# A change to a kernel

A Trainium2 kernel in Tile for eight cores. Each change is traced through the code before it is run; then its result is given, and at the end why.

## The inputs

From the reference program:

~~~python
D_MODEL = 1024
BATCH = 1
SEQ = 512
DEPTH = 2
N_MEM = 256
HEAD_DIM = 64
ROPE_DIM = HEAD_DIM // 4
ROPE_THETA = 500000.0
RMS_EPS = 1e-6
N_TOK_HEADS = 12
N_MEM_HEADS = 4
MIX_WIDTH = (N_TOK_HEADS + N_MEM_HEADS) * HEAD_DIM
MEM_Q = N_MEM_HEADS * HEAD_DIM
D_FF = ((8 * D_MODEL // 3 + 255) // 256) * 256
Q_BLOCK = 128
DSA_KV_RANK = 128
DSA_NOPE = HEAD_DIM - ROPE_DIM
IDX_HEADS = 8
IDX_DIM = 64
DSA_TOPK_MAX = 256
DSA_COLS = [N_TOK_HEADS * HEAD_DIM, DSA_KV_RANK, ROPE_DIM,
            IDX_HEADS * IDX_DIM, IDX_DIM, IDX_HEADS, MEM_Q]
NSA_GROUPS = 2
NSA_HPG = N_TOK_HEADS // NSA_GROUPS
CMP_LEN = 32
CMP_STRIDE = 16
CMP_HIDDEN = 128
SLC_LEN = 64
SLC_TOP_MAX = 16
WIN = 512
NSA_Q_BLOCK = 64
FORCE_SCORE = 1e9
NSA_KV = NSA_GROUPS * HEAD_DIM
NSA_COLS = [N_TOK_HEADS * HEAD_DIM, NSA_KV, NSA_KV, NSA_KV, NSA_KV, NSA_KV, NSA_KV,
            N_TOK_HEADS * 3, MEM_Q]
N_A = (DEPTH + 1) // 2
N_B = DEPTH // 2
kernel_name = "hybrid_dsa_nsa_memory_trunk"
def setup_float32(seed: int = 0) -> dict:
    key = jax.random.key(0)
    ks = jax.random.split(key, 24)
    def w(k, shape, fan_in):
        return jax.random.normal(k, shape, jnp.float32) * fan_in ** -0.5
    def gain(k, shape):
        return 1.0 + 0.02 * jax.random.normal(k, shape, jnp.float32)
    return {
        "x": jax.random.normal(ks[0], (BATCH, SEQ, D_MODEL), jnp.float32),
        "mem": jax.random.normal(ks[1], (BATCH, N_MEM, D_MODEL), jnp.float32),
        "attn_norm": gain(ks[2], (DEPTH, D_MODEL)),
        "mem_norm": gain(ks[3], (DEPTH, D_MODEL)),
        "ffn_norm": gain(ks[4], (DEPTH, D_MODEL)),
        "final_norm": gain(ks[5], (D_MODEL,)),
        "dsa_w_in": w(ks[6], (N_A, D_MODEL, sum(DSA_COLS)), D_MODEL),
        "dsa_ckv_norm": gain(ks[7], (N_A, DSA_KV_RANK)),
        "dsa_w_uk": w(ks[8], (N_A, DSA_KV_RANK, DSA_NOPE), DSA_KV_RANK),
        "dsa_w_uv": w(ks[9], (N_A, DSA_KV_RANK, HEAD_DIM), DSA_KV_RANK),
        "nsa_w_in": w(ks[10], (N_B, D_MODEL, sum(NSA_COLS)), D_MODEL),
        "nsa_cmp_pos_k": 0.1 * jax.random.normal(ks[11], (N_B, CMP_LEN, HEAD_DIM), jnp.float32),
        "nsa_cmp_pos_v": 0.1 * jax.random.normal(ks[12], (N_B, CMP_LEN, HEAD_DIM), jnp.float32),
        "nsa_cmp_k_w1": w(ks[13], (N_B, CMP_LEN * HEAD_DIM, CMP_HIDDEN), CMP_LEN * HEAD_DIM),
        "nsa_cmp_k_w2": w(ks[14], (N_B, CMP_HIDDEN, HEAD_DIM), CMP_HIDDEN),
        "nsa_cmp_v_w1": w(ks[15], (N_B, CMP_LEN * HEAD_DIM, CMP_HIDDEN), CMP_LEN * HEAD_DIM),
        "nsa_cmp_v_w2": w(ks[16], (N_B, CMP_HIDDEN, HEAD_DIM), CMP_HIDDEN),
        "mem_w_kv": w(ks[17], (DEPTH, D_MODEL, 2 * MEM_Q), D_MODEL),
        "w_o": w(ks[18], (DEPTH, MIX_WIDTH, D_MODEL), MIX_WIDTH),
        "ffn_w_in": w(ks[19], (DEPTH, D_MODEL, 2 * D_FF), D_MODEL),
        "ffn_w_down": w(ks[20], (DEPTH, D_FF, D_MODEL), D_FF),
    }
def setup_float32(seed=0):
    import zlib
    import numpy as np
    out = dict(_drawn_inputs(seed))
    spreads = {}
    factors = {'attn_norm': 2.761,
     'mem_norm': 8.0,
     'ffn_norm': 2.759,
     'final_norm': 7.303,
     'dsa_ckv_norm': 8.0,
     'nsa_cmp_pos_k': 8.0,
     'nsa_cmp_pos_v': 8.0}
    for name, (base, spread) in spreads.items():
        noise = np.random.default_rng([zlib.crc32(name.encode()), seed]).standard_normal(out[name].shape)
        drawn = base * np.exp(spread * noise) if base else spread * noise
        out[name] = __import__('jax').numpy.asarray(drawn.astype(out[name].dtype))
    for name, factor in factors.items():
        out[name] = (out[name] * factor).astype(out[name].dtype)
    return out
def setup_inputs():
    return {k: jnp.asarray(v).astype(jnp.bfloat16) for k, v in setup_float32(0).items()}
~~~

## The kernel

This version passes the check below. Parts that the changes do not touch are left out, as marked.

~~~python
import math
import numpy as np
import ml_dtypes
from concourse import mybir
import concourse.bass as bass
from concourse.kernels.custom_comms.mesh import tile_mesh_allgather_device, tile_mesh_alltoall_device
F32 = mybir.dt.float32
BF = mybir.dt.bfloat16
H16 = mybir.dt.float16
ACT = mybir.ActivationFunctionType
ALU = mybir.AluOpType
AX = mybir.AxisListType
# ... lines 13 to 29 left out
        for half in range(2):
# ... lines 31 to 50 left out
def kernel(tc, ins, outs):
    nc = tc.nc
    V, S, P, T, Y = nc.vector, nc.scalar, nc.gpsimd, nc.tensor, nc.sync
# ... lines 54 to 57 left out
    d_tabT = nc.inline_tensor(n_tabT, name="tabT")
    d_rot = nc.inline_tensor(n_rot, name="rot")
    d_idf = nc.inline_tensor(eye, name="idf")
    rows = np.arange(768)
# ... lines 62 to 67 left out
    with tc.sbuf_pool(name="sb", bufs=1) as sb, tc.sbuf_pool(name="rot", bufs=2) as rot, tc.sbuf_pool(name="rot3", bufs=3) as rot3, \
# ... lines 69 to 72 left out
        def po(shape, dt=F32):
            return ps1.tile(shape, dt, name="o", tag="o")
        def px(shape, dt=F32):
            return ps1.tile(shape, dt, name="x", tag="x")
        def pt(shape, dt=F32):
            return ptile("t", shape, dt)
        def pS():
            return ptile("S", [128, 2, 512], F32)
        def sbt(name, shape, dt=F32, tag=None):
            return sb.tile(shape, dt, name=name, tag=tag or name)
        warm = sbt("warm", [1, 2])
        V.memset(warm[:], 0.0)
        S.activation(out=warm[:], in_=warm[:], func=ACT.Exp)
# ... lines 86 to 92 left out
        S.dma_start(out=idf[:], in_=d_idf[:])
        load_x(Y, 0)
        S.dma_start(out=gall[0:16, :], in_=ins["attn_norm"].rearrange("a (k p) -> (a k) p", p=128))
# ... lines 96 to 101 left out
        S.dma_start(out=tab2[:], in_=d_tab[bass.ds(pid, 1)].rearrange("o u c -> (o u) c"))
# ... lines 103 to 124 left out
        tabT = sbt("tabT", [128, 2, 64])
# ... lines 126 to 129 left out
        V.tensor_copy(out=idb[:], in_=idf[:])
        idh = sbt("idh", [128, 128], H16)
        V.tensor_copy(out=idh[:], in_=idf[:])
# ... lines 133 to 139 left out
        V.tensor_tensor(out=istk[:], in0=idf[:, 0:64], in1=idf[:, 64:128], op=ALU.add)
        i2 = sbt("i2", [64, 128], H16)
        for half in range(2):
# ... lines 143 to 163 left out
        V.tensor_copy(out=gT[:, 0:16], in_=gps[:])
# ... lines 165 to 167 left out
        V.tensor_tensor(out=xgf[:], in0=xps[:], in1=gbc(0, 64), op=ALU.mult)
        xhl = sbt("xhl", [128, 8, 128], BF)
        S.copy(out=xhl[:, :, 0:64], in_=xgf[:])
        V.tensor_tensor(out=xhl[:, :, 64:128], in0=xgf[:], in1=xhl[:, :, 0:64], op=ALU.subtract)
        ss0 = sbt("ss0", [64, 1])
        junk = sbt("junk", [128, 1024], BF)
        S.activation(out=junk[0:64, :], in_=xt[:], func=ACT.Square, accum_out=ss0[:])
        V.tensor_scalar(out=ss0[:], in0=ss0[:], scalar1=1.0 / 1024, scalar2=EPS, op0=ALU.mult, op1=ALU.add)
# ... lines 176 to 178 left out
        V.tensor_scalar(out=rs8[:], in0=rs0[0:64, :], scalar1=0.125, scalar2=None, op0=ALU.mult)
        xT = sbt("xT0", [128, 8, 64], F32, "xr0")
        S.copy(out=xT[:], in_=xps[:])
        x16 = sbt("x16", [128, 8, 64], H16)
        V.tensor_copy(out=x16[:], in_=xgf[:])
# ... lines 184 to 194 left out
        V.tensor_scalar(out=c1[:], in0=c1[:], scalar1=rs0[:], scalar2=None, op0=ALU.mult)
# ... lines 196 to 198 left out
        S.copy(out=ks[:, 0], in_=kin_)
        V.tensor_tensor(out=ks[:, 1], in0=kin_, in1=ks[:, 0], op=ALU.subtract)
# ... lines 201 to 204 left out
        V.tensor_copy(out=kiT[:], in_=kps[:].rearrange("p a t -> p (a t)"))
# ... lines 206 to 209 left out
        S.copy(out=gT[:, 16:56], in_=gps2[:, 16:56])
# ... lines 211 to 231 left out
        V.tensor_scalar(out=sg[:], in0=c1[:, 208:216], scalar1=0.0, scalar2=2.0, op0=ALU.is_ge, op1=ALU.mult)
        V.tensor_scalar(out=sg[:], in0=sg[:], scalar1=-1.0, scalar2=None, op0=ALU.add)
        wabs = sbt("wabs", [64, 8])
        V.scalar_tensor_tensor(out=wabs[:], in0=c1[:, 208:216], scalar=8 ** -0.5 * 64 ** -0.5, in1=sg[:], op0=ALU.mult, op1=ALU.mult)
        V.tensor_scalar(out=wabs[:], in0=wabs[:], scalar1=rs0[:], scalar2=None, op0=ALU.mult)
# ... lines 237 to 242 left out
        V.tensor_tensor(out=qi[:], in0=qi[:], in1=wabs[:].unsqueeze(2).to_broadcast([64, 8, 64]), op=ALU.mult)
        qs = sbt("qs", [64, 8, 2, 64], H16)
        S.copy(out=qs[:, :, 0, :], in_=qi[:])
        V.tensor_tensor(out=qs[:, :, 1, :], in0=qi[:], in1=qs[:, :, 0, :], op=ALU.subtract)
# ... lines 247 to 250 left out
        S.copy(out=qiT[:], in_=qps[:].rearrange("p h d -> p (h d)"))
# ... lines 252 to 254 left out
        for half in range(2):
# ... lines 256 to 258 left out
        V.tensor_tensor(out=Wd[:], in0=istk[:].unsqueeze(1).to_broadcast([128, 4, 64]), in1=wsel[:].unsqueeze(2).to_broadcast([128, 4, 64]), op=ALU.mult)
        ss2 = sbt("ss2", [64, 1])
        S.activation(out=junk[0:64, 0:128], in_=c1[:, 0:128], func=ACT.Square, accum_out=ss2[:])
        rs2 = sbt("rs2", [64, 1])
        V.tensor_scalar(out=rs2[:], in0=ss2[:], scalar1=1.0 / 128, scalar2=EPS, op0=ALU.mult, op1=ALU.add)
        rsqrt(rs2[:], rs2[:], 1)
        ckn = sbt("ckn", [64, 128], H16)
        V.scalar_tensor_tensor(out=ckn[:], in0=c1[:, 0:128], scalar=rs2[:], in1=gck[:], op0=ALU.mult, op1=ALU.mult)
# ... lines 267 to 269 left out
        S.copy(out=ckT[:], in_=cps[:])
# ... lines 271 to 273 left out
        V.tensor_copy(out=kv16[:, 16:128], in_=kvp[:])
# ... lines 275 to 278 left out
        S.copy(out=pay[:], in_=kvt[:])
# ... lines 280 to 285 left out
        S.copy(out=kvm[:], in_=mq[:])
        kvmA = sbt("kvmA", [128, 8, 256], H16)
        tile_mesh_allgather_device(tc, kvmA[:], kvm[:], "R p f -> S p R f", replica_groups=GROUPS)
        cb = sbt("cb", [64, 512])
        V.tensor_scalar(out=cb[:], in0=posr2[0:64, 0:512], scalar1=tab[:, 32:33], scalar2=NEG, op0=ALU.is_gt, op1=ALU.mult)
        cb2 = sbt("cb2", [128, 256])
        V.tensor_scalar(out=cb2[:], in0=posr2[:, 0:256], scalar1=tab2[:, 33:34], scalar2=NEG, op0=ALU.is_gt, op1=ALU.mult)
# ... lines 293 to 300 left out
            r = rot3.tile([128, 2, 512], H16, name="R%d" % hp, tag="npT" if hp % 2 else "npp")
# ... lines 302 to 305 left out
        for half in range(2):
# ... lines 307 to 311 left out
        for half in range(2):
# ... lines 313 to 319 left out
        S.copy(out=sp1[:], in_=sps[:])
# ... lines 321 to 335 left out
        S.activation(out=q16[:, 0:512], in_=p3[0:64, 0, :], func=ACT.Identity, scale=rs8[:])
        S.activation(out=q16[:, 512:1024], in_=p3[0:64, 1, :], func=ACT.Identity, scale=rs8[:])
# ... lines 338 to 343 left out
        S.copy(out=qT[:], in_=qtp[:].rearrange("d h t -> d t h"))
# ... lines 345 to 353 left out
        def f_scores(tile):
            tile["sp"] = pS()
            tile["scores"](tile["sp"])
        def f_reduce(tile):
            subs, n, nr, sp = tile["subs"], len(tile["subs"]), tile["rows"], tile["sp"]
            mn = rot3.tile([128, 2, 2], F32, name="amn")
            nk = subs[0][1]
            V.tensor_reduce(out=mn[0:nr, :, 0:n], in_=sp[0:nr, :, 0:n * nk].rearrange("p s (m k) -> p s m k", m=n), axis=AX.X, op=ALU.max, negate=True)
            tile["mn"] = mn
        def f_exp(tile):
            nr, sp, mn = tile["rows"], tile["sp"], tile["mn"]
            pp = rot3.tile([128, 2, 512], H16, name="npp", tag="npp")
            ls = rot3.tile([128, 2, 2], F32, name="als")
            for s in range(2):
                for m, (off, nk) in enumerate(tile["subs"]):
                    S.activation(out=pp[0:nr, s, off:off + nk], in_=sp[0:nr, s, off:off + nk], func=ACT.Exp, bias=mn[0:nr, s, m:m + 1], accum_out=ls[0:nr, s, m:m + 1])
            tile["pp"], tile["ls"] = pp, ls
        def f_diag(tile):
            n, nr, ls = len(tile["subs"]), tile["rows"], tile["ls"]
            rl = rot3.tile([128, 2, 2], F32, name="arl")
            V.reciprocal(out=rl[0:nr, :, 0:n], in_=ls[0:nr, :, 0:n])
            D = rot3.tile([128, 2, 2, 128], H16, name="nD", tag="nD")
            gate = tile.get("gate")
            for s in range(2):
                for m in range(n):
                    if gate is not None:
                        V.tensor_scalar(out=D[0:nr, s, m, 0:nr], in0=idh[0:nr, 0:nr], scalar1=rl[0:nr, s, m:m + 1], scalar2=gate[:, s, m:m + 1], op0=ALU.mult, op1=ALU.mult)
                    elif s or tile.get("shadow"):
                        S.activation(out=D[0:nr, s, m, 0:nr], in_=idh[0:nr, 0:nr], func=ACT.Copy, scale=rl[0:nr, s, m:m + 1])
                    else:
                        V.tensor_scalar(out=D[0:nr, s, m, 0:nr], in0=idh[0:nr, 0:nr], scalar1=rl[0:nr, s, m:m + 1], scalar2=None, op0=ALU.mult)
            tile["D"] = D
        def f_T(tile):
            pp, D, nr = tile["pp"], tile["D"], tile["rows"]
            tile["tp"] = []
            for s in range(2):
                tp = pt([128, 4, 128])
                nb = 0
                for m, (off, nk) in enumerate(tile["subs"]):
                    for b in range(nk // 128):
                        T.matmul(tp[:, nb, 0:nr], lhsT=pp[0:nr, s, off + 128 * b:off + 128 * b + 128], rhs=D[0:nr, s, m, 0:nr], start=True, stop=True)
                        nb += 1
                tile["tp"].append((tp, nb))
        def f_copy(tile):
            nr = tile["rows"]
            pT = rot3.tile([128, 2, 4, 128], H16, name="npT", tag="npT")
            for s, (tp, nb) in enumerate(tile["tp"]):
                (S.copy if s or tile.get("shadow") else V.tensor_copy)(out=pT[:, s, 0:nb, 0:nr], in_=tp[:, 0:nb, 0:nr])
            tile["pT"] = pT
        def f_pv(tile):
            tile["pv"](tile["pT"])
        def stage_a(tile):
            f_scores(tile)
            f_reduce(tile)
            f_exp(tile)
            f_diag(tile)
        def stage_b(tile):
            f_T(tile)
            f_copy(tile)
            f_pv(tile)
# ... lines 414 to 418 left out
                if "before" in tile:
                    tile["before"]()
# ... lines 421 to 425 left out
        def mem_tile(l, qmv, oT, vm):
            b0 = 64 * l
            if l:
                qm = qmv
            else:
                mt = pt([128, 4, 64], H16)
                for h in range(4):
                    T.transpose(mt[b0:b0 + 64, h, :], qmv[:, 64 * h:64 * h + 64], idh[0:64, 0:64])
                qm = sbt("qm%d" % l, [128, 4, 64], H16)
                S.copy(out=qm[b0:b0 + 64], in_=mt[b0:b0 + 64])
            def scores(sp):
                for h in range(4):
                    c = 64 * (h % 2)
                    T.matmul(sp[c:c + 64, h // 2, 0:256], lhsT=qm[b0:b0 + 64, h, :], rhs=kvmA[b0:b0 + 64, h, :], start=True, stop=True)
            def pv(pT):
                op = pt([128, 2, 128])
                for pr in range(2):
                    for c in range(2):
                        T.matmul(op[:, pr, :], lhsT=vm[:, c, 2 * pr:2 * pr + 2, :].rearrange("p a d -> p (a d)"), rhs=pT[:, pr, c, :], start=c == 0, stop=c == 1)
                for half in range(2):
                    b = 64 * half
                    S.copy(out=oT[b:b + 64, 6:8, :], in_=op[b:b + 64, :, b:b + 64])
            return {"subs": ((0, 256),), "same": 2, "rows": 128, "scores": scores, "pv": pv}
        oT0 = sbt("oT0", [128, 8, 64], H16)
        vm0 = mem_values(0)
        mt0 = mem_tile(0, q16[:, 768:1024], oT0, vm0)
        vm1 = mem_values(1)
        def gate(dst, src):
            P.tensor_copy(out=dst, in_=src)
# ... lines 455 to 457 left out
        def load_wo(l, after):
            w = sbt("wo%d" % l, [128, 8, 1024], BF, "wo")
            gate(w[0:1, 0, 0:1], after)
            Y.dma_start(out=w[:], in_=ins["w_o"][l].rearrange("(k p) c -> p k c", p=128))
            wo.append(w)
        def load_ffn(l, after):
            g = sbt("wg%d" % l, [128, 2, 8, 352], BF, "wg")
            d = sbt("wd%d" % l, [128, 3, 1024], BF, "wd")
            for gu in range(2):
                gate(g[0:1, gu, 0, 0:1], after)
            gate(d[0:1, 0, 0:1], after)
            gate(d[0:1, 2, 0:1], after)
# ... lines 470 to 475 left out
            wg.append(g)
            wd.append(d)
        load_wo(0, kvAll[0:1, 0, 0:1])
        load_ffn(0, kvmA[0:1, 0, 0:1])
        wn = sbt("wn", [128, 8, 1828], BF, "win")
# ... lines 481 to 484 left out
        gate(wn[0:1, 0, 768:769], kvmA[0:1, 0, 0:1])
        Y.dma_start(out=wn[:, :, 768:1572], in_=wv[:, :, 768:1572])
        for kv, nm in enumerate(("k", "v")):
            Y.dma_start(out=w2[:, kv, :], in_=ins["nsa_cmp_%s_w2" % nm][0])
            Y.dma_start(out=pe[:, kv, :], in_=ins["nsa_cmp_pos_%s" % nm][0])
        def load_w1(after):
            for kv in range(2):
                gate(w1[0:1, kv, 0, 0:1], after)
            for kv, nm in enumerate(("k", "v")):
                Y.dma_start(out=w1[:, kv], in_=ins["nsa_cmp_%s_w1" % nm][0].rearrange("(q p) h -> p q h", p=128))
        def load_wn(after):
            for c in (0, 1572):
                gate(wn[0:1, 0, c:c + 1], after)
            Y.dma_start(out=wn[:, :, 0:768], in_=wv[:, :, 0:768])
            Y.dma_start(out=wn[:, :, 1572:1828], in_=wv[:, :, 1572:1828])
        HS = (slice(0, 32), slice(32, 64))
        def rstd(sq, n, nm, pp=px):
            sp = pp([64, 1])
            for k in range(8):
                T.matmul(sp[0:n, :], lhsT=sq[:, k, :], rhs=onesb[:], start=k == 0, stop=k == 7)
            rs = sbt(nm + "rs", [64, 1])
            V.tensor_scalar(out=rs[0:n, :], in0=sp[0:n, :], scalar1=1.0 / 1024, scalar2=EPS, op0=ALU.mult, op1=ALU.add)
# ... lines 507 to 510 left out
        def warmup(src, rhs, n):
            wp = pt([64, 512])
            m = src.shape[-1]
            for _ in range(n):
                T.matmul(wp[0:m, 0:rhs.shape[-1]], lhsT=src, rhs=rhs, start=True, stop=True)
        def mix(l, h, oT, xin, defer=False, before=None):
            pp = px([128, 8, 32])
            for m in range(8):
                for kk in range(8):
                    T.matmul(pp[:, m, :], lhsT=wo[l][:, kk, 128 * m:128 * m + 128], rhs=oT[:, kk, HS[h]], start=kk == 0, stop=kk == 7)
# ... lines 521 to 524 left out
            V.tensor_tensor(out=xa[:], in0=xin, in1=pp[:], op=ALU.add)
# ... lines 526 to 532 left out
            def scales():
                pq = pt if defer else px
# ... lines 535 to 539 left out
                if h:
                    r128 = sbt("r128%d" % l, [128, 32], F32, "r128")
                    S.copy(out=r128[:], in_=rs[:])
# ... lines 543 to 547 left out
                else:
                    hN = sbt("f%d1h" % l, [128, 320], BF, "fh1")
                    S.copy(out=hN[:, 256:288], in_=rs[:])
# ... lines 551 to 554 left out
            elif defer:
                late0.append(scales)
# ... lines 557 to 563 left out
        def ffn_send(l, h, hA):
            a = sbt("a%d%d" % (l, h), [128, 3, 256], BF, "ffa%d" % h)
            for c in range(3):
                n = 128 if c < 2 else 96
                gp = pS()
                for gu in range(2):
                    for k in range(8):
                        mm_ = T.matmul(gp[0:n, gu, 0:256], lhsT=wg[l][:, gu, k, 128 * c:128 * c + n], rhs=hA[:, :, k, :], start=k == 0, stop=k == 7)
# ... lines 572 to 576 left out
                V.tensor_tensor(out=gr[0:n], in0=gp[0:n, 0, 0:256].rearrange("p (r t) -> p r t", t=32), in1=rb, op=ALU.mult)
# ... lines 578 to 580 left out
                V.tensor_tensor(out=ur[0:n], in0=gp[0:n, 1, 0:256].rearrange("p (r t) -> p r t", t=32), in1=rb, op=ALU.mult)
# ... lines 582 to 584 left out
            for mm in range(4):
                dp = (px if mm % 2 else po)([128, 2, 256])
# ... lines 587 to 591 left out
                src = dp[:].rearrange("p q (s u) -> p s q u", u=32)
                (S.copy if mm % 2 else V.tensor_copy)(out=part[:, :, 2 * mm:2 * mm + 2, :], in_=src)
# ... lines 594 to 596 left out
        def ffn_recv(l, h, xa, part, rcv):
            if h and not l:
                warmup(part[:, 0, 0, :], wd[l][:, 0, 0:512], 12)
            yp = pt([128, 8, 32])
# ... lines 601 to 608 left out
        vp = pt([128, 4, 64], H16)
        for i in range(4):
            T.transpose(vp[:, i], vN[64:128, i].rearrange("d r p -> d (r p)"), idh[64:128, 64:128])
        S.copy(out=Vd[:], in_=vp[:].unsqueeze(2).to_broadcast([128, 4, 2, 64]))
# ... lines 613 to 615 left out
        V.tensor_scalar(out=mc0[:], in0=posr2[0:64, 0:128], scalar1=tab[:, 32:33], scalar2=NEG, op0=ALU.is_gt, op1=ALU.mult)
        st = [None, None]
        def dsa_tile(iis):
            subs = []
            off = 0
            for i in iis:
                subs.append((off, 128 * i + 128))
                off += 128 * i + 128
            def scores(sp):
                for s in range(2):
                    for i, (o, nk) in zip(iis, subs):
                        cols = slice(192 * i + 96 * s, 192 * i + 96 * s + 96)
                        T.matmul(sp[0:96, s, o:o + nk], lhsT=qTf[:, cols], rhs=kn[:, 0:i + 1], start=True, stop=False)
                        T.matmul(sp[0:96, s, o:o + nk], lhsT=edt[:, cols], rhs=Mb[:, 0:nk] if i else mc0[:], start=False, stop=True)
            def pv(pT):
                if iis[0] % 2 == 0:
                    OO.append(po([128, 2, 2, 96]))
                for s in range(2):
                    n = 0
                    for i in iis:
                        for b in range(i + 1):
                            T.matmul(OO[i // 2][:, i % 2, s, :], lhsT=Vd[:, b].rearrange("p a d -> p (a d)"), rhs=pT[:, s, n, 0:96], start=b == 0, stop=b == i)
                            n += 1
            return {"subs": tuple(subs), "same": iis[0] + 1 if len(iis) == 1 else 0, "rows": 96, "scores": scores, "pv": pv}
        def dsa_half(h):
            Of = OO[h][:].rearrange("p a s n -> p (a s n)")
            for par in range(2):
                b = 64 * par
                src = Of[b:b + 64, :].rearrange("d (t hp q) -> d hp t q", hp=6, q=2)[:, :, :, par]
                (S.copy if par else V.tensor_copy)(out=oT0[b:b + 64, 0:6, HS[h]], in_=src)
            st[h] = mix(0, h, oT0, xT[:, :, HS[h]])
# ... lines 647 to 649 left out
        mvp = pt([64, 128])
        T.matmul(mvp[:], lhsT=idf[64:128, 64:128], rhs=m8[64:128, :], start=True, stop=True)
        mg = sbt("mg", [64, 128])
        V.tensor_tensor(out=mg[:], in0=mvp[:], in1=m8[0:64, ::-1], op=ALU.max)
        thr = sbt("thr", [64, 1])
        V.tensor_reduce(out=thr[:], in_=mg[:], axis=AX.X, op=ALU.min)
        V.tensor_scalar(out=thr[:], in0=thr[:], scalar1=-1e29, scalar2=None, op0=ALU.max)
        Mb = sbt("Mb", [64, 512], BF)
        V.tensor_scalar(out=Mb[:], in0=sc[:], scalar1=thr[:], scalar2=NEG, op0=ALU.is_lt, op1=ALU.mult)
# ... lines 659 to 663 left out
        pr = []
        for h in range(2):
            pr.append(ffn_send(0, h, st[h][1]))
            if h:
                pass
            else:
                load_wn(pr[0][1][0:1, 0, 0:1])
        rc = sbt("rc", [128, 2, 8, 10], H16)
        for kv in range(2):
            for half in range(2):
                pp = pt([128, 32], BF)
                T.transpose(pp[64 * half:64 * half + 64, :], pe[:, kv, :], idb[0:32, 0:32])
                for ab in range(2):
                    S.copy(out=rc[64 * half:64 * half + 64, kv, :, 8 + ab],
                           in_=pp[64 * half:64 * half + 64, :].rearrange("d (ab p h) -> d ab p h", ab=2, h=2)[:, ab, :, half])
        mcb = sbt("mcb", [128, 544], BF)
        V.tensor_scalar(out=mcb[:], in0=posr2[:], scalar1=tab2[:, 32:33], scalar2=NEG, op0=ALU.is_gt, op1=ALU.mult)
        xb = [ffn_recv(0, h, st[h][0], *pr[h]) for h in range(2)]
        def layer1():
            hn = sbt("hn", [128, 8, 64], H16)
            sq1 = sbt("sq1", [128, 8, 64], BF)
            for h in range(2):
                gained(hn[:, :, HS[h]], xb[h][:], 1)
                S.activation(out=sq1[:, :, HS[h]], in_=xb[h][:], func=ACT.Square)
            def projT(dst, cols, src):
                for k in range(8):
                    T.matmul(dst, lhsT=cols(k), rhs=src[:, k, :], start=k == 0, stop=k == 7)
            def wcol(lo, n):
                return lambda k: wn[:, k, lo:lo + n]
            rs1 = rstd(sq1, 64, "n1")
            dg = sbt("n1dg", [64, 64])
            V.tensor_scalar(out=dg[:], in0=idf[0:64, 0:64], scalar1=rs1[:], scalar2=None, op0=ALU.mult)
            kvp1 = pt([128, 4, 64])
            qc = pS()
            mr = pS()
# ... lines 699 to 709 stand in the diff
            def bc(ap, n):
                return ap.unsqueeze(1).to_broadcast([128, n, 64])
            hn2 = sbt("hn2", [128, 8, 64], H16)
            P.tensor_tensor(out=hn2[:], in0=hn[:], in1=bc(rsB[:], 8), op=ALU.mult)
# ... lines 714 to 719 stand in the diff
            for g in range(2):
                for par in range(2):
                    S.copy(out=qw[64 * g:64 * g + 64].rearrange("p t (c q) -> p q c t", q=2)[:, par],
                           in_=qc[64 * par:64 * par + 64, g, 0:192].rearrange("p (c t) -> p c t", t=64))
            ta = sbt("rka1", [128, 2, 64])
            V.tensor_tensor(out=ta[:], in0=payk, in1=bc(tabT[:, 0], 2), op=ALU.mult)
            tb = sbt("rkb1", [128, 2, 64])
            V.tensor_tensor(out=tb[:], in0=kr[:], in1=bc(tabT[:, 1], 2), op=ALU.mult)
# ... lines 728 to 739 stand in the diff
            qTr_ = sbt("qTr", [128, 64, 6], H16)
            qa = sbt("rqa1", [128, 64, 6], F32, "xgf")
            V.tensor_tensor(out=qa[:], in0=qw[:], in1=qb(tabR[:, 0]), op=ALU.mult)
            qs_ = sbt("rqb1", [128, 64, 6], F32, "junk")
            V.tensor_tensor(out=qs_[:], in0=mr[:, 0, 0:384].rearrange("p (t j) -> p t j", j=6), in1=qb(tabR[:, 1]), op=ALU.mult)
# ... lines 745 to 761 stand in the diff
                        src = ccv[64 * g:64 * g + 64, kv].rearrange("d (i p h) -> d p i h", i=4, h=2)[:, :, :, half]
                        S.copy(out=rc[64 * half:64 * half + 64, kv, :, 4 * g:4 * g + 4], in_=src)
            gsb = sbt("gsb", [64, 36])
            S.activation(out=gsb[:], in_=gp[:], func=ACT.Tanh, scale=0.5)
            V.tensor_scalar(out=gsb[:], in0=gsb[:], scalar1=0.5, scalar2=0.5, op0=ALU.mult, op1=ALU.add)
            gd = dr.tile([2, 384, 3], F32, name="gd")
            for g in range(2):
                Y.dma_start(out=gd[g].rearrange("(t j) b -> t (j b)", j=6), in_=gsb[:, 18 * g:18 * g + 18])
            grow = sbt("grow", [96, 2, 4, 3])
# ... lines 771 to 780 stand in the diff
                    for q in range(8):
                        T.matmul(ap_[:, kv, ab, :], lhsT=w1[:, kv, 8 * ab + q, :], rhs=rc[:, kv, q, :], start=q == 0, stop=q == 7)
            AB = sbt("AB", [128, 2, 2, 10])
            V.tensor_copy(out=AB[:], in_=ap_[:])
            ABA = sbt("ABA", [128, 8, 40], F32, "qit")
            tile_mesh_allgather_device(tc, ABA[:], AB[:].rearrange("p a b c -> p (a b c)"), "R p f -> S p R f", replica_groups=GROUPS)
            load_wo(1, ABA[0:1, 0, 0:1])
# ... lines 788 to 794 stand in the diff
                b0 = 64 * g
# ... lines 796 to 828 stand in the diff
                vp = pt([128, 4, 128], H16)
                for i in range(4):
                    T.transpose(vp[:, i], vN1[:, br, i].rearrange("d r p -> d (r p)"), idh[:])
                for hh in range(2):
# ... lines 833 to 842 stand in the diff
            gxs = {}
            pre = sbt("pre", [128, 2, 8, 8])
            P.memset(pre[:], 0.0)
            def cmp_pre():
                ab = ABA[:].rearrange("p r (kv ab c) -> p r kv ab c", kv=2, ab=2)
                lo = ab[:, :, :, 0, 0:8].rearrange("p r kv m -> p kv m r")
                hi = ab[:, :, :, 1, 0:8].rearrange("p r kv m -> p kv m r")
                P.tensor_tensor(out=pre[:, :, :, 0:7], in0=lo[:, :, :, 0:7], in1=hi[:, :, :, 1:8], op=ALU.add)
                P.tensor_tensor(out=pre[:].rearrange("p kv (g i) r -> p kv g i r", g=2)[:, :, :, 0:3, 7],
                                in0=lo.rearrange("p kv (g i) r -> p kv g i r", g=2)[:, :, :, 0:3, 7],
                                in1=hi.rearrange("p kv (g i) r -> p kv g i r", g=2)[:, :, :, 1:4, 0], op=ALU.add)
                pf = pre[:].rearrange("p kv m r -> p kv (m r)")
                P.tensor_tensor(out=pf, in0=pf, in1=bia[:].unsqueeze(2).to_broadcast([128, 2, 64]), op=ALU.add)
                gx = sbt("gx", [128, 2, 64])
                P.tensor_tensor(out=gx[:], in0=pf, in1=pf, op=ALU.mult)
# ... lines 858 to 860 left out
            def cmp_act():
                S.activation(out=gxs["gx"][:], in_=gxs["gx"][:], func=ACT.Tanh, scale=math.sqrt(2 / math.pi))
            def cmp_gy():
                gx, pf = gxs["gx"], gxs["pf"]
                gy = sbt("gy", [128, 2, 2, 32], H16)
                V.scalar_tensor_tensor(out=gy[:].rearrange("p a g c -> p a (g c)"), in0=gx[:], scalar=1.0, in1=pf, op0=ALU.add, op1=ALU.mult)
                gxs["gy"] = gy
            def cmp_kv():
                gy = gxs["gy"]
                kcT = sbt("kcT", [128, 31], H16)
                vcd = sbt("vcd", [31, 2, 2, 64], H16)
                kq = px([128, 160])
                for g in range(2):
                    T.matmul(kq[64 * g:64 * g + 64, 0:31], lhsT=w2[:, 0, :], rhs=gy[:, 0, g, 0:31], start=True, stop=True)
                for g in range(2):
                    T.matmul(kq[0:31, 32 + 64 * g:96 + 64 * g], lhsT=gy[:, 1, g, 0:31], rhs=w2[:, 1, :], start=True, stop=True)
                S.activation(out=kcT[:], in_=kq[:, 0:31], func=ACT.Copy, scale=0.5)
                S.activation(out=vcd[:], in_=kq[0:31, 32:160].rearrange("p (g d) -> p g d", g=2).unsqueeze(2).to_broadcast([31, 2, 2, 64]), func=ACT.Copy, scale=0.5)
                gxs["k"], gxs["v"] = kcT, vcd
            pcT = sbt("pcT", [31, 2, 4, 96], H16)
            mn = sbt("cmn", [96, 8])
            pc = sbt("pc", [96, 8, 31])
            ls = sbt("cls", [96, 8])
            ph = sbt("ph", [96, 8, 31], H16)
            def cmp_scores():
                css = [px([128, 4, 32]), pt([128, 4, 32])]
                for g in range(2):
                    b0 = 64 * g
                    for i in range(4):
                        cols = slice(96 * i, 96 * i + 96)
                        T.matmul(css[g][0:96, i, 0:31], lhsT=qTc[b0:b0 + 64, cols], rhs=gxs["k"][b0:b0 + 64, :], start=True, stop=False)
                        T.matmul(css[g][0:96, i, 0:31], lhsT=ent[b0:b0 + 64, cols], rhs=mcb[b0:b0 + 64, 512:543], start=False, stop=True)
                for g in range(2):
                    gs = slice(4 * g, 4 * g + 4)
                    V.tensor_reduce(out=mn[:, gs], in_=css[g][0:96, :, 0:31], axis=AX.X, op=ALU.max, negate=True)
                    V.tensor_scalar(out=mn[:, gs], in0=mn[:, gs], scalar1=1e29, scalar2=None, op0=ALU.min)
                    V.tensor_tensor(out=pc[:, gs], in0=css[g][0:96, :, 0:31], in1=mn[:, gs].unsqueeze(2).to_broadcast([96, 4, 31]), op=ALU.add)
            def cmp_norm():
                V.tensor_reduce(out=ls[:], in_=pc[:], axis=AX.X, op=ALU.add)
                V.tensor_scalar(out=ls[:], in0=ls[:], scalar1=1e-30, scalar2=None, op0=ALU.max)
                V.reciprocal(out=ls[:], in_=ls[:])
                V.tensor_tensor(out=ls[:], in0=ls[:], in1=grow[:].rearrange("p g i b -> p (g i) b")[:, :, 0], op=ALU.mult)
                V.tensor_tensor(out=ph[:], in0=pc[:], in1=ls[:].unsqueeze(2).to_broadcast([96, 8, 31]), op=ALU.mult)
            def cmp_T():
                tcp = px([31, 8, 96], H16)
                for a in range(8):
                    T.transpose(tcp[:, a, :], ph[:, a, :], idh[0:96, 0:96])
                S.copy(out=pcT[:].rearrange("p g i n -> p (g i) n"), in_=tcp[:])
            oS = sbt("oS", [128, 1, 6, 64], F32, "xhl")
            def nsa_evac(h):
                for par in range(2):
# ... lines 912 to 918 stand in the diff
                    T.matmul(oc[:, g], lhsT=gxs["v"][:, g].rearrange("p a d -> p (a d)"),
                             rhs=pcT[:, g, 2 * h:2 * h + 2, :].rearrange("p a n -> p (a n)"), start=True, stop=True)
                return oc
            def nsa_add(h, oc):
                for par in range(2):
                    b = 64 * par
                    for g in range(2):
                        src = oc[b:b + 64, g].rearrange("d (t hp q) -> d hp t q", hp=3, q=2)[:, :, :, par]
# ... lines 927 to 975 stand in the diff
        with tc.manual_schedule(engines={mybir.EngineType.PE, mybir.EngineType.Activation, mybir.EngineType.DVE}):
            layer1()
        pr = [ffn_send(1, h, st1[h][1]) for h in range(2)]
        for h in range(2):
            xf = ffn_recv(1, h, st1[h][0], *pr[h])
            sq = sbt("fin%dsq" % h, [128, 8, 32], BF, "nsq%d" % h)
            S.activation(out=sq[:], in_=xf[:], func=ACT.Square)
            yg = sbt("yg%d" % h, [128, 8, 32], H16)
            gained(yg[:], xf[:], 6)
            yp = pt([32, 8, 128], H16)
            for k in range(8):
                T.transpose(yp[:, k, :], yg[:, k, :], idh[:])
            rsf = rstd(sq, 32, "fin%d" % h)
            y = sbt("y%d" % h, [32, 1024], BF)
# ... lines 990 to 996 left out
~~~

## The check

Each version is built for the chip and then run in the instruction-level simulator with its race detector on. The run must end, and the outputs must be finite and agree with the reference within bounds. A version can fail by a data race, a semaphore race, a deadlock, NaN or inf, wrong values, a read of memory that it has not written, or a refusal by the build. The simulator fills memory that was never written with NaN and refuses most reads of bytes that still belong to an earlier tile. Tile gives a tile its slot at its first write; tiles of one tag take their slots in the order in which the code first writes them, while other ready work may be reordered; a deadlock over slots is found when the kernel is built.

## Change 1, to the kernel above

~~~diff
--- before.py
+++ after.py
@@ -699,11 +699,9 @@
             ccv = mr[:, 1, 0:128].rearrange("p (a t) -> p a t", t=64)
             for b in range(4):
                 projT(kvp1[:, b, :], wcol(1024 + 128 * b, 128), hn)
-            for c in range(4):
-                projT(qc[:, c // 3, 64 * (c % 3):64 * (c % 3) + 64], wcol(128 * c, 128), hn)
             rb = px([128, 64])
             T.matmul(rb[:], lhsT=onesf[:], rhs=dg[:], start=True, stop=True)
-            for c in range(4, 6):
+            for c in range(6):
                 projT(qc[:, c // 3, 64 * (c % 3):64 * (c % 3) + 64], wcol(128 * c, 128), hn)
             rsB = sbt("rsB", [128, 64])
             S.copy(out=rsB[:], in_=rb[:])
@@ -714,6 +712,10 @@
             pay1 = sbt("pay1", [128, 4, 64], H16)
             V.tensor_tensor(out=pay1[:], in0=kvp1[:], in1=bc(rsB[:], 4), op=ALU.mult)
             payk = pay1[:].rearrange("p (b x) t -> p b x t", x=2)[:, :, 0]
+            rsB8 = sbt("rsB8", [128, 64])
+            V.tensor_scalar(out=rsB8[:], in0=rsB[:], scalar1=0.125, scalar2=None, op0=ALU.mult)
+            tabR = sbt("tabR", [128, 2, 64])
+            V.tensor_tensor(out=tabR[:], in0=tabT[:], in1=bc(rsB8[:], 2), op=ALU.mult)
             kr = pt([128, 2, 64])
             T.matmul(kr[:], lhsT=rotm[:], rhs=payk, start=True, stop=True)
             qw = sbt("qw", [128, 64, 6], H16)
@@ -728,12 +730,15 @@
             V.tensor_tensor(out=payk, in0=ta[:], in1=tb[:], op=ALU.add)
             kvA = sbt("kvA", [128, 8, 256], H16, "rcv")
             tile_mesh_allgather_device(tc, kvA[:], pay1[:].rearrange("p b t -> p (b t)"), "R p f -> S p R f", replica_groups=GROUPS)
-            rsB8 = sbt("rsB8", [128, 64])
-            V.tensor_scalar(out=rsB8[:], in0=rsB[:], scalar1=0.125, scalar2=None, op0=ALU.mult)
-            tabR = sbt("tabR", [128, 2, 64])
-            V.tensor_tensor(out=tabR[:], in0=tabT[:], in1=bc(rsB8[:], 2), op=ALU.mult)
             def qb(ap):
                 return ap.unsqueeze(2).to_broadcast([128, 64, 6])
+            for c in range(2):
+                projT(mr[:, 1, 128 + 64 * c:192 + 64 * c], wcol(1572 + 128 * c, 128), hn2)
+            for kv in range(2):
+                projT(ccv[:, kv], wcol(768 + 128 * kv, 128), hn2)
+            gp = pt([64, 36])
+            for k in range(8):
+                T.matmul(gp[:], lhsT=hn2[:, k, :], rhs=wn[:, k, 1536:1572], start=k == 0, stop=k == 7)
             T.matmul(mr[:, 0, 0:384], lhsT=rotm[:], rhs=qw[:].rearrange("p t j -> p (t j)"), start=True, stop=True)
             qTc_ = sbt("qTc", [128, 64, 6], H16)
             P.tensor_tensor(out=qTc_[:], in0=qw[:], in1=qb(rsB8[:]), op=ALU.mult)
@@ -745,17 +750,10 @@
             V.tensor_tensor(out=qTr_[:], in0=qa[:], in1=qs_[:], op=ALU.add)
             qTc = qTc_[:].rearrange("p t j -> p (t j)")
             qTr = qTr_[:].rearrange("p t j -> p (t j)")
-            for c in range(2):
-                projT(mr[:, 1, 128 + 64 * c:192 + 64 * c], wcol(1572 + 128 * c, 128), hn2)
-            for kv in range(2):
-                projT(ccv[:, kv], wcol(768 + 128 * kv, 128), hn2)
             qm1 = sbt("qm1", [128, 4, 64], H16)
             qmv_ = qm1[64:128].rearrange("p (c q) t -> p q c t", q=2)
             for par in range(2):
                 S.activation(out=qmv_[:, par], in_=mr[64 * par:64 * par + 64, 1, 128:256].rearrange("p (c t) -> p c t", t=64), func=ACT.Copy, scale=0.125)
-            gp = pt([64, 36])
-            for k in range(8):
-                T.matmul(gp[:], lhsT=hn2[:, k, :], rhs=wn[:, k, 1536:1572], start=k == 0, stop=k == 7)
             for kv in range(2):
                 for half in range(2):
                     for g in range(2):
@@ -771,10 +769,6 @@
             for g in range(2):
                 Y.dma_start(out=grow[:, g], in_=gd[g].rearrange("(a p) b -> p a b", p=96))
             oT1 = sbt("oT1", [128, 8, 64], H16)
-            mt1 = mem_tile(1, qm1, oT1, vm1)
-            f_scores(mt1)
-            f_reduce(mt1)
-            f_exp(mt1)
             ap_ = px([128, 2, 2, 10])
             for kv in range(2):
                 for ab in range(2):
@@ -788,7 +782,6 @@
             load_ffn(1, ABA[0:1, 0, 0:1])
             bia = sbt("bia", [128, 2])
             V.tensor_tensor(out=bia[:], in0=AB[:, :, 0, 8], in1=AB[:, :, 1, 9], op=ALU.add)
-            f_diag(mt1)
             kvn = kvA[:].rearrange("d r (b i p) -> d b i r p", b=4, i=4)
             OG = []
             def nsa_score(dst, g, i, br):
@@ -796,33 +789,75 @@
                 cols = slice(96 * i, 96 * i + 96)
                 T.matmul(dst, lhsT=qTr[b0:b0 + 64, cols], rhs=kvn[b0:b0 + 64, 2 * br, 0:i + 1], start=True, stop=False)
                 T.matmul(dst[:, 128 * i:128 * i + 128], lhsT=ent[b0:b0 + 64, cols], rhs=mcb[b0:b0 + 64, 128 * i:128 * i + 128], start=False, stop=True)
-            def nsa_pv(pT, s, n, g, i, br):
+            def nsa_pv(pT, n, g, i, br):
                 for b in range(i + 1):
-                    T.matmul(OG[i // 2][:, g, i % 2, :], lhsT=Vn[:, br, b, g].rearrange("p a d -> p (a d)"), rhs=pT[:, s, n + b, 0:96], start=br + b == 0, stop=br == 1 and b == i)
-            def nsa_pair(i):
-                nk = 128 * i + 128
-                def scores(sp):
-                    for g in range(2):
-                        for br in range(2):
-                            nsa_score(sp[0:96, g, nk * br:nk * br + nk], g, i, br)
-                def pv(pT):
-                    if i == 0:
-                        OG.append(po([128, 2, 2, 96]))
-                    for g in range(2):
-                        for br in range(2):
-                            nsa_pv(pT, g, br * (i + 1), g, i, br)
-                return {"subs": ((0, nk), (nk, nk)), "same": i + 1, "rows": 96, "scores": scores, "pv": pv, "gate": grow[:, :, i, 1:3]}
-            def nsa_tile(g, i):
+                    T.matmul(OG[i // 2][:, g, i % 2, :], lhsT=Vn[:, br, b, g].rearrange("p a d -> p (a d)"), rhs=pT[:, n + b, 0:96], start=br + b == 0, stop=br == 1 and b == i)
+            def nsa_pair(g, i):
                 nk = 128 * i + 128
                 def scores(sp):
                     for br in range(2):
-                        nsa_score(sp[0:96, br, 0:nk], g, i, br)
+                        nsa_score(sp[0:96, nk * br:nk * br + nk], g, i, br)
                 def pv(pT):
-                    if g == 0 and i == 2:
+                    if i == 0 and g == 0:
                         OG.append(po([128, 2, 2, 96]))
                     for br in range(2):
-                        nsa_pv(pT, br, 0, g, i, br)
-                return {"subs": ((0, nk),), "same": i + 1, "rows": 96, "scores": scores, "pv": pv, "gate": grow[:, g, i, 1:3].unsqueeze(2)}
+                        nsa_pv(pT, br * (i + 1), g, i, br)
+                return {"n": 2, "nk": nk, "rows": 96, "scores": scores, "pv": pv, "gate": [grow[:, g, i, 1 + br:2 + br] for br in range(2)]}
+            def nsa_unit(g, i, br):
+                nk = 128 * i + 128
+                def scores(sp):
+                    nsa_score(sp[0:96, 0:nk], g, i, br)
+                def pv(pT):
+                    if g == 0 and i == 2 and br == 0:
+                        OG.append(po([128, 2, 2, 96]))
+                    nsa_pv(pT, 0, g, i, br)
+                return {"n": 1, "nk": nk, "rows": 96, "scores": scores, "pv": pv, "gate": [grow[:, g, i, 1 + br:2 + br]]}
+            mo = []
+            def mem_unit(pr):
+                def scores(sp):
+                    for c in range(2):
+                        T.matmul(sp[64 * c:64 * c + 64, 0:256], lhsT=qm1[64:128, 2 * pr + c, :], rhs=kvmA[64:128, 2 * pr + c, :], start=True, stop=True)
+                def pv(pT):
+                    if pr == 0:
+                        mo.append(po([128, 2, 128]))
+                    for c in range(2):
+                        T.matmul(mo[0][:, pr, :], lhsT=vm1[:, c, 2 * pr:2 * pr + 2, :].rearrange("p a d -> p (a d)"), rhs=pT[:, c, :], start=c == 0, stop=c == 1)
+                    if pr == 1:
+                        for half in range(2):
+                            b = 64 * half
+                            S.copy(out=oT1[b:b + 64, 6:8, :], in_=mo[0][b:b + 64, :, b:b + 64])
+                return {"n": 1, "nk": 256, "rows": 128, "scores": scores, "pv": pv, "gate": None}
+            banks = [pS(), pS()]
+            def u_scores(i):
+                u = units[i]
+                u["sp"] = banks[(i // 2) % 2][:, i % 2, :]
+                u["scores"](u["sp"])
+            def u_reduce(u):
+                n, nk, nr = u["n"], u["nk"], u["rows"]
+                u["mn"] = rot3.tile([128, 2], F32, name="amn")
+                V.tensor_reduce(out=u["mn"][0:nr, 0:n], in_=u["sp"][0:nr, 0:n * nk].rearrange("p (m k) -> p m k", m=n), axis=AX.X, op=ALU.max, negate=True)
+            def u_exp(u):
+                n, nk, nr = u["n"], u["nk"], u["rows"]
+                u["pp"] = rot3.tile([128, 512], H16, name="npp", tag="npp")
+                u["ls"] = rot3.tile([128, 2], F32, name="als")
+                for m in range(n):
+                    S.activation(out=u["pp"][0:nr, nk * m:nk * m + nk], in_=u["sp"][0:nr, nk * m:nk * m + nk], func=ACT.Exp, bias=u["mn"][0:nr, m:m + 1], accum_out=u["ls"][0:nr, m:m + 1])
+            def u_diag(u):
+                n, nr = u["n"], u["rows"]
+                rl = rot3.tile([128, 2], F32, name="arl")
+                V.reciprocal(out=rl[0:nr, 0:n], in_=u["ls"][0:nr, 0:n])
+                u["D"] = rot3.tile([128, 2, 128], H16, name="nD", tag="nD")
+                for m in range(n):
+                    V.tensor_scalar(out=u["D"][0:nr, m, 0:nr], in0=idh[0:nr, 0:nr], scalar1=rl[0:nr, m:m + 1], scalar2=u["gate"][m] if u["gate"] else None, op0=ALU.mult, **({"op1": ALU.mult} if u["gate"] else {}))
+            def u_T(u):
+                n, nk, nr = u["n"], u["nk"], u["rows"]
+                u["tp"] = pt([128, 4, 128])
+                for b in range(n * nk // 128):
+                    T.matmul(u["tp"][:, b, 0:nr], lhsT=u["pp"][0:nr, 128 * b:128 * b + 128], rhs=u["D"][0:nr, 128 * b // nk, 0:nr], start=True, stop=True)
+            def u_copy(u):
+                nb, nr = u["n"] * u["nk"] // 128, u["rows"]
+                u["pT"] = rot3.tile([128, 4, 128], H16, name="npT", tag="npT")
+                S.copy(out=u["pT"][:, 0:nb, 0:nr], in_=u["tp"][:, 0:nb, 0:nr])
             Vn = sbt("Vn", [128, 2, 4, 2, 2, 64], H16, "rcv2")
             vN1 = sbt("vN1", [128, 2, 4, 8, 16], H16, "qs")
             def values(br):
@@ -833,10 +868,14 @@
                     src = vp[:, 2 * hh:2 * hh + 2].rearrange("p i (g d) -> p (i g) d", g=2).unsqueeze(2).to_broadcast([128, 4, 2, 64])
                     dst = Vn[:, br, 2 * hh:2 * hh + 2].rearrange("p i g a d -> p (i g) a d")
                     (S.copy if hh else V.tensor_copy)(out=dst, in_=src)
-            tl = [mt1, nsa_pair(0), nsa_pair(1), nsa_tile(0, 2), nsa_tile(1, 2), nsa_tile(0, 3), nsa_tile(1, 3)]
-            f_scores(tl[1])
-            f_scores(tl[2])
-            f_reduce(tl[1])
+            units = [nsa_pair(0, 0), nsa_pair(1, 0), nsa_pair(0, 1), nsa_pair(1, 1), mem_unit(0), mem_unit(1)]
+            units += [nsa_unit(g, i, br) for i in (2, 3) for g in range(2) for br in range(2)]
+            for i in range(4):
+                u_scores(i)
+            u_reduce(units[0])
+            u_exp(units[0])
+            u_reduce(units[1])
+            u_diag(units[0])
             for br in range(2):
                 lo = 64 + 128 * br
                 P.tensor_copy(out=vN1[:, br], in_=kvA[:, :, lo:lo + 64].rearrange("d r (i p) -> d i r p", i=4))
@@ -912,7 +951,7 @@
                     b = 64 * par
                     for g in range(2):
                         src = OG[h][b:b + 64, g].rearrange("d a n -> d (a n)").rearrange("d (t hp q) -> d hp t q", hp=3, q=2)[:, :, :, par]
-                        (S.copy if par else V.tensor_copy)(out=oS[b:b + 64, 0, 3 * g:3 * g + 3, HS[h]], in_=src)
+                        V.tensor_copy(out=oS[b:b + 64, 0, 3 * g:3 * g + 3, HS[h]], in_=src)
             def nsa_oc(h):
                 oc = px([128, 2, 192])
                 for g in range(2):
@@ -927,49 +966,31 @@
                         hs = (slice(b, b + 64), slice(3 * g, 3 * g + 3), HS[h])
                         V.tensor_tensor(out=oT1[hs], in0=oS[hs[0], 0, hs[1], hs[2]], in1=src, op=ALU.add)
             cmp_pre()
-            n = len(tl)
-            f_exp(tl[1])
-            f_T(tl[0])
-            f_reduce(tl[2])
-            f_copy(tl[0])
-            f_diag(tl[1])
-            f_pv(tl[0])
-            f_scores(tl[3])
-            for k in range(1, n):
-                f_T(tl[k])
-                if k == 3:
-                    cmp_act()
+            n = len(units)
+            def cmp_exp():
+                S.activation(out=pc[:], in_=pc[:], func=ACT.Exp)
+                cmp_norm()
+            def mid():
+                nsa_add(0, nsa_oc(0))
+            extras = {0: [lambda: values(0), lambda: values(1)], 4: [lambda: nsa_evac(0)], 5: [cmp_act], 6: [cmp_gy], 7: [cmp_kv], 8: [cmp_scores], 9: [cmp_exp], 11: [cmp_T], 12: [mid]}
+            for k in range(n):
+                u_T(units[k])
                 if k + 2 < n:
-                    f_reduce(tl[k + 2])
-                if k == 3:
-                    nsa_evac(0)
-                    cmp_gy()
+                    u_reduce(units[k + 2])
                 if k + 1 < n:
-                    f_exp(tl[k + 1])
-                f_copy(tl[k])
+                    u_exp(units[k + 1])
+                u_copy(units[k])
                 if k + 1 < n:
-                    f_diag(tl[k + 1])
-                if k + 3 < n:
-                    f_scores(tl[k + 3])
-                if k == 1:
-                    values(0)
-                    values(1)
-                if k == 3:
-                    cmp_kv()
-                if k == 4:
-                    cmp_scores()
-                if k == 5:
-                    S.activation(out=pc[:], in_=pc[:], func=ACT.Exp)
-                    cmp_norm()
-                if k == 6:
-                    oc = nsa_oc(0)
-                    nsa_add(0, oc)
-                f_pv(tl[k])
-                if k == 5:
-                    cmp_T()
+                    u_diag(units[k + 1])
+                if k + 4 < n:
+                    u_scores(k + 4)
+                if k:
+                    units[k - 1]["pv"](units[k - 1]["pT"])
+                for f in extras.get(k, ()):
+                    f()
+            units[-1]["pv"](units[-1]["pT"])
             nsa_evac(1)
-            oc = nsa_oc(1)
-            nsa_add(1, oc)
+            nsa_add(1, nsa_oc(1))
             st1[0] = mix(1, 0, oT1, xb[0][:], defer=True)
             st1[1] = mix(1, 1, oT1, xb[1][:], before=late0.pop)
         st1 = [None, None]
~~~

### Trace

1. Hunks in diff order.
 - 699: all six `qc` projections move after `rb`.
 - 714/730: `rsB8` and `tabR` are computed earlier. The `mr[:, 1, ...]` and `ccv` projections and `gp` (tag t) move ahead of the `mr[:, 0, 0:384]` rotation matmul.
 - 745: those lines leave their old place.
 - 771/788: `mt1` is no longer made or diagonalised.
 - 796: two-branch tiles become units. `nsa_pair(g, i)`, `nsa_unit` and `mem_unit` use tags S, t, o, npp, npT, nD, amn, als and arl.
 - 833: 14 units and a new prologue.
 - 912: `nsa_evac` uses DVE only.
 - 927: a new loop with an `extras` table.

2. Early projections. `qc` per bank has c = 0..2 and 3..5, each a closed k = 0..7 group with `start=k == 0`. The start of c=1 clears only the bits of c=0, whose sum is finished. `rb` is in tag x, another bank. `rsB8` reads `rsB`, written by `S.copy(out=rsB[:], in_=rb[:])` above it. `tabR` reads `tabT`, which `ta` uses too, and `bc` is defined before. The `qTr` reads of `tabR` come later. Closed.

3. Does the moved `gp` stall on tag t? The order is `kvp1`, `kr`, `gp`. If t has two slots, `gp` takes that of `kvp1`, whose last printed read is `pay1`, issued earlier on DVE. `kr` is read by `tb`, also earlier, so even one slot would be free. The inputs are `hn2` from Pool, which needs only `hn` and `rsB`, and `wn` columns 1536:1572, inside the loaded 768:1572. No cycle.

4. `mr` bank 1 now gets columns 128:256 and then 0:128 (`ccv`) before bank 0 gets the rotation. Each group is complete before the next begins. Readers (`qmv_`, the `rc` copies, `qs_`) follow in code, and Tile orders them.

5. Tag S: `banks = [pS(), pS()]`. `ptile` is left out, so the count of slots is not printed. `banks` keeps two tiles live together, so two are needed, and they likely exist. The last reads of `qc` are the `qw` copies; those of `mr` are `qs_`, `qmv_` and `rc`. All precede `u_scores(0)`. `banks[0]` is written first by unit 0 and `banks[1]` by unit 2, matching call order. No later pS call stands inside layer1's printed code until `ffn_send`, after all unit reads.

6. Bank rotation: unit i uses `banks[(i // 2) % 2][:, i % 2, :]`, so units 0, 4, 8, 12 share one 2 KiB bank. At k=0, `u_scores(4)` overwrites unit 0, whose reduce and exp stand in the prologue. At k=5, unit 9 overwrites unit 5: reduce(5) was at k=3, exp(5) at k=4. At k=9, unit 13 overwrites unit 9, exp at k=8. At k=10, k+4=14 stops. PE writes after those reads through Tile's semaphores.

7. Row tiles: the PSUM page of the Trainium skill says different row tiles must not write one bank at once. Within a unit, `qTr[b0:...]` and `ent[b0:...]` use the same b0. Units with other b0 reach that bank only after the reads between. `mem_unit` uses rows 64:128 for both c, with outputs at partitions 0 and 64. Closed.

8. Shapes. Pair i=1: nk=256, n=2, 512 columns, which fills `sp`. `u_reduce` views [96, 2, 256] into `mn[0:96, 0:2]`. `u_T` makes 4 blocks, D index `128 * b // nk` = 0,0,1,1. The pv starts at `br * 2`. Pair i=0: two blocks, D 0,1. Unit i=3: nk=512, four blocks, D all 0. Memory: rows 128, two blocks, `pT[:, c, :]` is [128,128]. Every column read was written: the first score matmul spans `dst`, and the causal one adds the last 128.

9. `u_diag` operands: `rl` [96,1] and `grow[:, g, i, 1 + br:2 + br]` [96,1], both F32 SBUF. For memory the gate is None, so scalar2 is None and op1 is absent, the builder's usual form. Does the earlier diag of unit 0 read `grow` too soon? Its DMAs are already issued from `gsb` through `gd`, and Tile waits on them; `gsb` needs only `gp`. No cycle.

10. Tag o, one slot in `ps1` if that pool has bufs=1. First writes: `OG[0]` at k=1 (pv 0), `mo` at k=5 (pv 4), `OG[1]` at k=7 (pv 6). Is each predecessor finished? pv(3) runs at k=4, then extras[4] runs `nsa_evac(0)`, the last reader of `OG[0]`. pv(5) at k=6 writes `mo[0][:, 1, :]` and ACT copies it out. Then `nsa_unit(0, 2, 0)` appends. Last reads always precede.

11. Could a start clear an open sum? Single units (0,2,0) and (0,2,1) hold one group open from k=7 to k=8. The matmuls between, in `OG[1]`'s bank, are none: u_T goes to t, cmp to x. The next start, unit 8, comes after stop at `br == 1 and b == i`. The same holds for i=3, and `OG[i // 2]` is index 1 for both.

12. Tag x: `ap_`, then `kq` at k=7, `css[0]` at k=8, `tcp` at k=11, `oc` at k=12 and after the loop, then `mix`. Each is read out in its own extra: `kq` by ACT, `css` by DVE, `tcp` by `pcT`, `oc` by `nsa_add`. Tag t: `tp0`, two `vp`, `tp1`, ..., `tp8`, `css[1]`, `tp9`. `u_copy(k)` precedes the extras, and `css[1]` is read inside `cmp_scores`. No slot wait points forward.

13. rot3 with three slots: at step k, `mn` k+1 and k+2 are live; `pp` k, k+1; `pT` k-1, k; `D` k, k+1. Two at most, so three suffice.

14. Order of the compression chain: act 5, gy 6, kv 7, scores 8, exp and norm 9, T 11, `mid` 12. Each reads only what an earlier step wrote; `cmp_pre` comes before the loop and `gxs["gx"]` stands ready. `Vn` comes from `values` at k=0, before pv(0) at k=1. `oS` half 0 is written at 4 and read at 12. `oT1[.., 6:8]` is written at k=6, before `mix`.

15. Closures: `g, i, br, pr` are parameters, so no late binding; `units` is bound before `u_scores`. `qb` is defined before `qTc_`, and no printed line still uses `tl` or `mt1`. SBUF gains no large name.

16. The riskiest new access is the single o slot passing from `OG[0]` to `mo` to `OG[1]`, closed by `nsa_evac(0)` at extras 4 and the copy under `if pr == 1`. Nothing found reaches a failure; the unprinted pool sizes are the remaining doubt. The forecast is that the version passes.

Verdict before the run: it passes the check (chance of passing: 87 in 100).

### Result

The version passed the check.

## Why change 1 passed

A near version read memory that it had not written, or went out of bounds:

~~~text
concourse.bass_interp.WorkerFailure: Worker process crashed during simulation: 1 (exit code 1), 2 (exit code 1), 3 (exit code 1), 4 (exit code 1), 5 (exit code 1), 6 (exit code 1), 7 (exit code 1), 8 (exit code 1)
Worker 1 raised RuntimeError: Attempt to read data for sbuf tensor Vn_1519 (id: 199) accessed memory that's potentially conflicting with
- rcv01_1192 (line 82, id: 167)
(The other workers' errors are in this exception's `raised`, and on stderr.)
~~~

From that version to this one:

~~~diff
--- before.py
+++ after.py
@@ -973,5 +973,5 @@
             def mid():
                 nsa_add(0, nsa_oc(0))
-            extras = {0: [lambda: values(0)], 1: [lambda: values(1)], 4: [lambda: nsa_evac(0)], 5: [cmp_act], 6: [cmp_gy], 7: [cmp_kv], 8: [cmp_scores], 9: [cmp_exp], 11: [cmp_T], 12: [mid]}
+            extras = {0: [lambda: values(0), lambda: values(1)], 4: [lambda: nsa_evac(0)], 5: [cmp_act], 6: [cmp_gy], 7: [cmp_kv], 8: [cmp_scores], 9: [cmp_exp], 11: [cmp_T], 12: [mid]}
             for k in range(n):
                 u_T(units[k])
~~~

The most fragile order is that of the values against the first product. `units[0]` is `nsa_pair(0, 0)`. Its `pv` runs `for br in range(2)`, so `nsa_pv` reads `Vn[:, 0, 0, 0]` and then `Vn[:, 1, 0, 0]` as weights. It is called at k=1, by `units[k - 1]["pv"](units[k - 1]["pT"])`, and that line stands ahead of `for f in extras.get(k, ())`. Extras of step 1 are therefore too late for it.

Here `extras` holds `0: [lambda: values(0), lambda: values(1)]`. Both branches of `Vn` are copied at the end of k=0, before that call.

The near version had `values(1)` under key 1, so at k=1 the product read the br=1 half before any copy wrote it. `values(0)` had already given `Vn` its slot in tag `rcv2`, where the other half still held an earlier tile's bytes. The message names exactly this: a read of `Vn_1519` conflicting with `rcv01_1192`, likely the tile that had the slot before. Moving that one entry is the only difference between the versions.

The rule is the check's, confirmed by the message: for most reads, bytes of a tile must be written under that tile before they are read. In the kernel before the change, both `values` calls stood under `if k == 1:` ahead of `f_pv(tl[k])`.

The trace in hindsight. The forecast was right. Step 14 decided it: "`Vn` comes from `values` at k=0, before pv(0) at k=1" is the order that the near version broke. Step 16 ranked the o slot as the riskiest access instead; the near run points to the `Vn` order. Recounted against the code, one count is wrong: step 1 says that all six `qc` projections move after `rb`, but `for c in range(4, 6)` already stood there, so only four move; nothing later rests on it. Step 5 (slots of `ptile`), step 10 (one o slot, put as an if) and step 14 (`gxs["gx"]`, set in left-out lines) rested on lines not printed. The pass settles the doubt over pool sizes for the build and the simulator; a chip was not run.

To carry over. When a pipelined loop is re-cut so that a product runs one step after its unit, check that every branch its first call reads is written in an earlier step, counting whether the step's extras come before or after the product.
